# A change to a kernel

A Trainium2 kernel in Tile for eight cores. Each change is traced through the code before it is run; then its result is given, and at the end why.

## The inputs

From the reference program:

~~~python
D_MODEL = 2048
BATCH = 1
SEQ = 256
DEPTH = 2
N_MIXERS = 2
N_LAYERS_A = (DEPTH + N_MIXERS - 1) // N_MIXERS
N_LAYERS_B = DEPTH // N_MIXERS
CHUNK = 64
EPS = 1e-6
A_HEADS = 8
A_DV = D_MODEL // A_HEADS
A_DK = A_DV // 2
A_QK = A_HEADS * A_DK
A_V = A_HEADS * A_DV
A_IN = 2 * A_QK + 2 * A_V + 4 * A_HEADS
B_EXPAND = 128
B_HEADS = D_MODEL // B_EXPAND
B_DK = B_EXPAND
B_DV = D_MODEL // B_HEADS
B_F = B_HEADS * B_DK
B_V = B_HEADS * B_DV
B_IN = 3 * B_F + 2 * B_V
D_FF = 5504
CONV_W = 3
kernel_name = "hybrid_mlstm_hgrn2_convglu_encoder"
_drawn_inputs = setup_float32
def setup_float32(seed: int = 0) -> dict:
    key = jax.random.key(0)
    ks = jax.random.split(key, 20)
    f32 = jnp.float32
    nrm = lambda k, shape, scale: jax.random.normal(k, shape, f32) * scale
    i_bias = -3.0 + 0.1 * jax.random.normal(ks[0], (N_LAYERS_A, 2, A_HEADS), f32)
    f_bias = jnp.linspace(3.0, 6.0, A_HEADS, dtype=f32) + 0.1 * jax.random.normal(ks[1], (N_LAYERS_A, 2, A_HEADS), f32)
    b_gate = jnp.stack([i_bias[:, 0], f_bias[:, 0], i_bias[:, 1], f_bias[:, 1]], axis=1).reshape(N_LAYERS_A, 4 * A_HEADS)
    return {
        "x": jax.random.normal(ks[2], (BATCH, SEQ, D_MODEL), f32),
        "norm_mix_g": 1.0 + nrm(ks[3], (DEPTH, D_MODEL), 0.02),
        "norm_ffn_g": 1.0 + nrm(ks[4], (DEPTH, D_MODEL), 0.02),
        "mlstm_w_in": nrm(ks[5], (N_LAYERS_A, D_MODEL, A_IN), D_MODEL ** -0.5),
        "mlstm_b_gate": b_gate,
        "mlstm_head_g": 1.0 + nrm(ks[6], (N_LAYERS_A, A_V), 0.02),
        "mlstm_w_out": nrm(ks[7], (N_LAYERS_A, A_V, D_MODEL), A_V ** -0.5),
        "hgrn_w_in": nrm(ks[8], (N_LAYERS_B, D_MODEL, B_IN), D_MODEL ** -0.5),
        "hgrn_lb": nrm(ks[9], (DEPTH, B_F), 0.5),
        "hgrn_head_g": 1.0 + nrm(ks[10], (N_LAYERS_B, B_V), 0.02),
        "hgrn_w_out": nrm(ks[11], (N_LAYERS_B, B_V, D_MODEL), B_V ** -0.5),
        "ffn_w_up": nrm(ks[12], (DEPTH, D_MODEL, 2 * D_FF), D_MODEL ** -0.5),
        "ffn_conv_w": nrm(ks[13], (DEPTH, CONV_W, D_FF), CONV_W ** -0.5),
        "ffn_conv_b": nrm(ks[14], (DEPTH, D_FF), 0.02),
        "ffn_w_down": nrm(ks[15], (DEPTH, D_FF, D_MODEL), D_FF ** -0.5),
        "final_g": 1.0 + nrm(ks[16], (D_MODEL,), 0.02),
    }
def setup_float32(seed=0):
    import zlib
    import numpy as np
    out = dict(_drawn_inputs(seed))
    spreads = {}
    factors = {'mlstm_head_g': 3.77,
     'hgrn_head_g': 21.318,
     'ffn_conv_b': 3.556,
     'final_g': 8.444,
     'norm_ffn_g': 3.522}
    for name, (base, spread) in spreads.items():
        noise = np.random.default_rng([zlib.crc32(name.encode()), seed]).standard_normal(out[name].shape)
        drawn = base * np.exp(spread * noise) if base else spread * noise
        out[name] = __import__('jax').numpy.asarray(drawn.astype(out[name].dtype))
    for name, factor in factors.items():
        out[name] = (out[name] * factor).astype(out[name].dtype)
    return out
def setup_inputs():
    return {k: jnp.asarray(v).astype(jnp.bfloat16) for k, v in setup_float32(0).items()}
~~~

## The kernel

This version passes the check below. Parts that the changes do not touch are left out, as marked.

~~~python
import ml_dtypes
import numpy as np
import concourse.bass as bass
from concourse import mybir
ALL = ("core_a", "core_b", "hbm")
G8 = [list(range(8))]
BF = mybir.dt.bfloat16
F32 = mybir.dt.float32
U8 = mybir.dt.uint8
AF = mybir.ActivationFunctionType
ALU = mybir.AluOpType
AX = mybir.AxisListType
T = 256
D = 2048
FF = 688
EPS = 1e-6
HS_LEVELS = [128, 64, 32, 16, 8, 4, 2]
IN_PIECES = [[(0, 128), (128, 256)], [(0, 129), (129, 256)]]
OUT_PIECES = [[(0, 127), (127, 256)], [(0, 128), (128, 256)]]
def input_shard_spec():
    return {
        "norm_ffn_g": (None, ALL),
# ... lines 23 to 46 left out
    cb = np.concatenate([np.eye(128), np.eye(128)[::-1], pre, pre.T] + tmat[0] + tmat[1], axis=1).astype(ml_dtypes.bfloat16)
# ... lines 48 to 65 left out
class Arena:
    serial = 0
    def __init__(self, pool, base, size):
        self.pool, self.base, self.size = pool, base, size
        self.reset()
    def reset(self):
        self.used, self.slots = 0, {}
        Arena.serial += 1
        self.gen = Arena.serial
    def tile(self, shape, dt, name, tag=None, bufs=1):
        key = tag or name
        if key not in self.slots:
            n = 1
            for d in shape[1:]:
                n *= d
            n = (n * {BF: 2, F32: 4, U8: 1}[dt] + 31) // 32 * 32
            self.slots[key] = self.base + self.used
            self.used += n * bufs
            assert self.used <= self.size, (key, self.base, self.used, self.size)
        return self.pool.tile(
            list(shape), dt, name=name, tag=f"{key}_{self.base}_{self.gen}", bufs=bufs, offset=self.slots[key]
        )
def kernel(tc, ins, outs):
    nc = tc.nc
    cb_np, cf_np, um_np = _constants()
    cb_d = nc.inline_tensor(cb_np, name="cb_d")
    cf_d = nc.inline_tensor(cf_np, name="cf_d")
    um_d = nc.inline_tensor(um_np, name="um_d")
    V, S, P, TE, SP = nc.vector, nc.scalar, nc.gpsimd, nc.tensor, nc.sync
    with tc.sbuf_pool(name="sb", bufs=1) as pool, tc.psum_pool(name="ps", bufs=8) as pp:
# ... lines 96 to 105 left out
        def ps(shape=(128, 512), dt=F32):
            return pp.tile(list(shape), dt, name="ps", tag="ps")
        def view(t, off, dims):
            a = t[:]
            return bass.AP(a.tensor, a.offset + off, [list(a.ap[0])] + [list(d) for d in dims])
        def gate(dma, inst):
            tc.add_manual_dep(
                dma.ins,
                inst.ins.name,
                mybir.DependencyInfo(mybir.DependencyClass.Sync, mybir.DependencyReason.DATA),
                reason="load order",
            )
# ... lines 118 to 121 left out
        vr = wp.tile([80, 128], BF, name="vr")
        V.memset(vr[:], 0.0)
        bg = wp.tile([128, 32], BF, name="bg")
# ... lines 125 to 128 left out
        for l in range(2):
            P.dma_start(vr[32 + 15 * l : 47 + 15 * l, :], ins["ffn_conv_w"][l, :, 0:640].rearrange("j (r p) -> j r p", p=128))
        P.dma_start(vr[62:68, 0:48], ins["ffn_conv_w"][:, :, 640:688].rearrange("l j p -> (l j) p"))
        P.dma_start(vr[68:78, :], ins["ffn_conv_b"][:, 0:640].rearrange("l (r p) -> l r p", p=128))
        P.dma_start(vr[78:80, 0:48], ins["ffn_conv_b"][:, 640:688])
        P.dma_start(vr[28:32, :], ins["hgrn_lb"].rearrange("l (r p) -> l r p", p=128))
        P.dma_start(vr[22:24, :], row(ins["final_g"][:], 2))
        P.dma_start(vr[26:28, :], row(ins["hgrn_head_g"][0], 2))
        xt = arenas["wdn"].tile([128, 2, D], BF, name="xt")
        for tt in range(2):
            SP.dma_start(xt[:, tt, :], ins["x"][0, tt * 128 : tt * 128 + 128, :])
        cb = wp.tile([128, 20 * 128], BF, name="cb")
        cf = wp.tile([128, 384 + 258], F32, name="cf")
        um = wp.tile([128, 6 * 256], U8, name="um")
        row = lambda a, n: a.rearrange("(r p) -> r p", p=128)
        vra = wp.tile([16, 128], BF, name="vra")
        SP.dma_start(cb[:, 0:512], cb_d[:, 0:512])
        SP.dma_start(vra[:], row(ins["norm_mix_g"][0], 16))
        pid = SP.partition_id()
        mw = ins["mlstm_w_in"][0].rearrange("(k p) c -> p k c", p=128)
        wvg = rA.tile([128, 16, 288], BF, name="wvg")
        wq = rA.tile([128, 16, 128], BF, name="wq")
        wk = rA.tile([128, 16, 128], BF, name="wk")
        wo = rA.tile([128, 16, 256], BF, name="wo")
        SP.dma_start(wvg[:, :, 256:288], mw[:, :, 6144:6176])
        for kg in range(4):
            k = slice(4 * kg, 4 * kg + 4)
            SP.dma_start(wvg[:, k, 0:256], mw[:, k, bass.ds(2048 + pid * 256, 256)])
        SP.dma_start(wq[:], mw[:, :, bass.ds(pid * 128, 128)])
        SP.dma_start(cf[:], cf_d[:, :])
        SP.dma_start(wk[:], mw[:, :, bass.ds(1024 + pid * 128, 128)])
        for kg in range(2):
            k = slice(8 * kg, 8 * kg + 8)
            SP.dma_start(wo[:, k, :], mw[:, k, bass.ds(4096 + pid * 256, 256)])
        xo = ph.tile([128, 2, 256], BF, name="xo")
        SP.dma_start(xo[:], ins["x"][0, :, bass.ds(pid * 256, 256)].rearrange("(t p) c -> p t c", p=128))
        SP.dma_start(vr[20:22, :], row(ins["norm_mix_g"][1, bass.ds(pid * 256, 256)], 2))
        def load_wout(src, after=None):
            t = arenas["wout"].tile([128, 16, 256], BF, name="wout")
            for kg in range(2):
                k = slice(8 * kg, 8 * kg + 8)
                d = SP.dma_start(t[:, k, :], src.rearrange("(k p) c -> p k c", p=128)[:, k, :])
                if after is not None:
                    gate(d, after)
            return t
        def new_up():
            arenas["wup"].reset()
            t = arenas["wup"].tile([128, 16, 2 * FF], BF, name="wup")
            rem = arenas["wup"].tile([128, 16, 112], BF, name="wrem")
            V.memset(rem[:, :, 48:64], 0.0)
            return t, rem
        def copy_remainders(up):
            t, rem = up
            for half in range(2):
                V.tensor_copy(rem[:, :, half * 64 : half * 64 + 48], t[:, :, half * FF + 640 : half * FF + 688])
        def load_up(t, l, half, kgs=range(4), after=None):
            src = ins["ffn_w_up"][l].rearrange("(k p) c -> p k c", p=128)
            for kg in kgs:
                k = slice(4 * kg, 4 * kg + 4)
                d = SP.dma_start(t[0][:, k, half * FF : half * FF + FF], src[:, k, bass.ds(half * 5504 + pid * FF, FF)])
                if after is not None:
                    gate(d, after)
        def load_down(l, after=None):
            arenas["wdn"].reset()
            t = arenas["wdn"].tile([128, 5, D], BF, name="wdn")
            src = ins["ffn_w_down"][l]
            for m in range(6):
                d = SP.dma_start(t[:, m, :] if m < 5 else wdr[0:48, :], src[m * 128 : min(m * 128 + 128, FF), :])
                if after is not None:
                    gate(d, after)
            return t
# ... lines 200 to 205 left out
        onesb = wp.tile([128, 1], BF, name="onesb")
        V.memset(onesb[:], 1.0)
        onesm = wp.tile([128, 128], BF, name="onesm")
        V.memset(onesm[:], 1.0)
        onesf = wp.tile([128, 256], F32, name="onesf")
        V.memset(onesf[:], 1.0)
        epst = wp.tile([128, 1], F32, name="epst")
        V.memset(epst[:], EPS)
        mhalf = wp.tile([128, 2], F32, name="mhalf")
        V.memset(mhalf[:], -0.5)
        gz = com.tile([128, 2, 2, 2, 2, 2], BF, name="gz")
        V.memset(gz[:], 0.0)
        gT = com.tile([128, 6, T], BF, name="gT")
        V.memset(gT[:, 5, :], 0.0)
        wdr = wp.tile([128, D], BF, name="wdr")
        V.memset(wdr[:], 0.0)
        asb = com.tile([128, 6, 258], BF, name="asb")
        V.memset(asb[:], 0.0)
        v1 = ph.tile([128, 2, 258], BF, name="v1")
        V.memset(v1[:, :, 256:258], 1.0)
        wps = ps()
        for _ in range(36):
            TE.matmul(wps[:, 0:128], onesm[:], onesm[:], start=True, stop=True)
        ga = wp.tile([128, 16], F32, name="ga")
        ga_ps = ps((128, 1024), BF)
        ssq0 = ph.tile([128, 2], F32, name="ssq0")
        junk = arenas["wdn"].tile([128, D], BF, name="junk")
        rs0 = ph.tile([128, 2], F32, name="rs0")
        hn0 = rA.tile([128, 16, T], BF, name="hn0")
        pts = [ps((128, 1024), BF) for _ in range(4)]
        for tt in range(2):
# ... lines 237 to 242 left out
        for tt in range(2):
# ... lines 244 to 252 left out
        vec = wp.tile([128, 80], F32, name="vec")
        col = lambda c, n=1: vec[:, c : c + n]
        hg = wp.tile([128, 4], F32, name="hg")
        lb = wp.tile([128, 2], F32, name="lb")
        oml2 = wp.tile([128, 2], F32, name="oml2")
        omln2 = wp.tile([128, 2], F32, name="omln2")
        lbp = wp.tile([128, 2], F32, name="lbp")
        def small_vectors():
            vt_ps = ps((128, 1024), BF)
            TE.transpose(vt_ps[:, 0:80], vr[:], idb[0:80, 0:80])
            V.tensor_copy(vec[:], vt_ps[:, 0:80])
            V.tensor_scalar(hg[:], col(24, 4), 0.5, None, ALU.mult)
        def lower_bounds():
            V.tensor_tensor(lb[:], col(30, 2), col(28, 2), ALU.subtract)
            S.activation(lb[:], lb[:], AF.Tanh, scale=0.5)
            V.tensor_scalar(lb[:], lb[:], 0.5, 0.5, ALU.mult, ALU.add)
            V.tensor_scalar(oml2[:], lb[:], -0.5, 0.5, ALU.mult, ALU.add)
            V.tensor_scalar(omln2[:], lb[:], 0.5, -0.5, ALU.mult, ALU.add)
            V.tensor_scalar(lbp[:], lb[:], 0.5, 0.5, ALU.mult, ALU.add)
        hT = com.tile([128, 2, T], F32, name="hT")
        def own_residual():
            pt = ps((128, 1024), BF)
            for ft in range(2):
                for tt in range(2):
                    o = ft * 256 + tt * 128
                    TE.transpose(pt[:, o : o + 128], xo[:, tt, ft * 128 : ft * 128 + 128], idb)
            V.tensor_copy(hT[:].rearrange("p f t -> p (f t)"), pt[:, 0:512])
        wout_m = load_wout(ins["mlstm_w_out"][0])
        wup0 = new_up()
        load_up(wup0, 0, 1)
        def warm(n):
            wps = ps()
            for _ in range(n):
                TE.matmul(wps[:, 0:256], onesm[:], cb[:, 0:256], start=True, stop=True)
        def gather(name, src, n, stream):
            w = (n + 15) // 16 * 16
            buf = com.tile([128, 8, 264], BF, name="xch", tag="xch" + stream, bufs=2)
            dst = buf[:, :, 0:n]
            with tc.collective(replica_groups=G8, shared_outs=[dst], sems=1, stream=stream) as cc:
                inc = cc.remote_dma_broadcast_einops(dst, src, remote_sem=cc.sems[0], repeat="R p f -> S p R f")
                cc.wait_inc(cc.sems[0], inc, acquire=[dst])
            return buf
        def alltoall(name, src, n, stream):
            buf = com.tile([128, 8, 264], BF, name="xch", tag="xch" + stream, bufs=2)
            dst = buf[:, :, 0:n]
            with tc.collective(replica_groups=G8, shared_outs=[dst], sems=1, stream=stream) as cc:
                inc = cc.remote_dma_broadcast_einops(dst, src, remote_sem=cc.sems[0], rearrange="R p S f -> S p R f")
                cc.wait_inc(cc.sems[0], inc, acquire=[dst])
            return buf
        def send_h(lo, hi, gcol, stream):
            n = hi - lo
            n0, n1 = min(n, 128), n - 128
            pay = com.tile([128, 264], BF, name="pay", tag="pay" + stream, bufs=2)
            sq = com.tile([128, 2, 130], BF, name="sq", tag="sq" + stream, bufs=2)
            S.activation(sq[:, :, 0:n], hT[:, :, lo:hi], AF.Square)
            sv = pay[:, 2 * n : 2 * n + 4]
            V.memset(sv, 0.0)
            V.tensor_scalar(pay[:, 0:n], hT[:, 0, lo:hi], col(gcol), None, ALU.mult)
            V.tensor_scalar(pay[:, n : 2 * n], hT[:, 1, lo:hi], col(gcol + 1), None, ALU.mult)
            def finish():
                sp_ = ps()
                for ft in range(2):
                    TE.matmul(sp_[0:n0, 0:1], sq[:, ft, 0:n0], onesb[:], start=ft == 0, stop=ft == 1)
                if n1 > 0:
                    for ft in range(2):
                        TE.matmul(sp_[0:n1, 1:2], sq[:, ft, 128:n], onesb[:], start=ft == 0, stop=ft == 1)
                last = None
                for c in range(2 if n1 > 0 else 1):
                    m = n1 if c else n0
                    V.tensor_copy(sv[0:m, 2 * c : 2 * c + 1], sp_[0:m, c : c + 1])
                    last = V.tensor_tensor(
                        sv[0:m, 2 * c + 1 : 2 * c + 2], sp_[0:m, c : c + 1], sv[0:m, 2 * c : 2 * c + 1], ALU.subtract
                    )
                return gather("h", pay[:, 0 : 2 * n + 4], 2 * n + 4, stream), last
            return finish
        arrived = {}
        def token_rstd(buf, n, stream):
            rs = com.tile([128, 2], F32, name="rs", tag="rs" + stream, bufs=2)
            sv = buf[:, :, 2 * n : 2 * n + 4].rearrange("p r (c a) -> p c r a", a=2)
            arrived["h" + stream] = V.tensor_reduce(rs[:], sv, AX.XY, ALU.add)
            V.tensor_scalar(rs[:], rs[:], 1.0 / D, EPS, ALU.mult, ALU.add)
            P.tensor_tensor(rs[:], rs[:], mhalf[:], ALU.pow)
            return rs
        def row_rstd(buf, lo, hi, rbc, stream):
            n = hi - lo
            rs = token_rstd(buf, n, stream)
            dg = com.tile([128, 128], F32, name="dg", tag="dg" + stream, bufs=1)
            n0 = min(n, 128)
            V.tensor_scalar(dg[:], idf, rs[:, 0:1], None, ALU.mult)
            bp = ps()
            TE.matmul(bp[:, 0:n0], onesf[0:n0, 0:128], dg[0:n0, 0:n0], start=True, stop=True)
            if n > 128:
                TE.matmul(bp[:, 128:n], onesf[0 : n - 128, 0:128], rs[0 : n - 128, 1:2], start=True, stop=True)
            S.copy(rbc[:, lo:hi], bp[:, 0:n])
        def out_proj(yall, wout, lo, hi):
            n = hi - lo
            def half(ft):
                op = ps()
                for k in range(16):
                    TE.matmul(
                        op[:, 0:n],
                        wout[:, k, ft * 128 : ft * 128 + 128],
                        yall[:, k // 2, (k % 2) * n : (k % 2) * n + n],
                        start=k == 0,
                        stop=k == 15,
                    )
                V.tensor_tensor(hT[:, ft, lo:hi], hT[:, ft, lo:hi], op[:, 0:n], ALU.add)
            return half
        def mixer_end(yall, wout, gcol, l):
            a, b = [out_proj(yall[j], wout, *IN_PIECES[l][j]) for j in range(2)]
            a(0)
            a(1)
            fa = send_h(*IN_PIECES[l][0], gcol, "A")
            b(0)
            ha, _ = fa()
            b(1)
            fb = send_h(*IN_PIECES[l][1], gcol, "B")
            hb, last = fb()
            warm(13)
            return [ha, hb], last
        def head_stats(num, nseg):
            w = 256 // nseg
            ss = com.tile([128, 2], F32, name="ss", tag="ss", bufs=2)
            jk = ph.tile([128, 256], BF, name="jk", tag="jk", bufs=2)
            for s in range(nseg):
                S.activation(jk[:, s * w : s * w + w], num[:, s * w : s * w + w], AF.Square, accum_out=ss[:, s : s + 1])
            P.tensor_scalar(ss[:, 0:nseg], ss[:, 0:nseg], 1.0 / w, EPS, ALU.mult, ALU.add)
            P.tensor_tensor(ss[:, 0:nseg], ss[:, 0:nseg], mhalf[:, 0:nseg], ALU.pow)
            return ss
        def head_scale(num, ss, nseg):
            w = 256 // nseg
            yn = ph.tile([128, 256], F32, name="yn", tag="yn", bufs=2)
            for s in range(nseg):
                o, i = yn[:, s * w : s * w + w], num[:, s * w : s * w + w]
                if s:
                    S.activation(o, i, AF.Copy, scale=ss[:, s : s + 1])
                else:
                    V.tensor_scalar(o, i, ss[:, s : s + 1], None, ALU.mult)
            return yn
        def head_send(yns, gate, l):
            yps = []
            for j in range(2):
                yp = ps()
                for vt in range(2):
                    TE.transpose(yp[:, vt * 128 : vt * 128 + 128], yns[j][:, vt * 128 : vt * 128 + 128], idf)
                yps.append(yp[:, 0:256].rearrange("p (v t) -> p v t", v=2))
            warm(13)
            out = []
            for p, (lo, hi) in enumerate(IN_PIECES[l]):
                yt = ph.tile([128, 2, 129], BF, name="yt", tag="yt", bufs=2)
                yv = yt[:].rearrange("p v t -> p (v t)")[:, 0 : 2 * (hi - lo)]
                yo = yv.rearrange("p (v t) -> p v t", v=2)
                for j in range(2):
                    a, b = max(lo, j * 128), min(hi, j * 128 + 128)
                    if a < b:
                        V.tensor_tensor(
                            yo[:, :, a - lo : b - lo], yps[j][:, :, a - j * 128 : b - j * 128], gate[:, :, a:b], ALU.mult
                        )
                out.append(gather("y", yv, 2 * (hi - lo), "AB"[p]))
            return out
        def log_sigmoid_parts(dst, src, tmp):
            S.activation(tmp, src, AF.Abs)
            S.activation(tmp, tmp, AF.Exp, scale=-1.0)
            S.activation(tmp, tmp, AF.Ln, bias=1.0)
            V.scalar_tensor_tensor(dst, src, 0.0, tmp, ALU.min, ALU.subtract)
# ... lines 418 to 426 left out
        g4 = ph.tile([128, 2, 4], F32, name="g4")
        mine = lambda a: a.rearrange("p (j h) -> p j h", j=4)[:, :, bass.ds(pidv, 1)]
        for tt in range(2):
# ... lines 430 to 432 left out
        lft = ph.tile([128, 2, 2], F32, name="lft")
        lfs = ph.tile([128, 2, 2], F32, name="lfs")
# ... lines 435 to 445 left out
        for tt in range(2):
# ... lines 447 to 454 left out
        u_t = ph.tile([128, 2, 2], F32, name="u_t")
# ... lines 456 to 461 left out
        rbc0 = ph.tile([128, T], F32, name="rbc0")
        dgs = []
        for tt in range(2):
            dg = com.tile([128, 128], F32, name="dg", tag="dg" + "AB"[tt])
# ... lines 466 to 478 left out
        Br = ph.tile([2, T], F32, name="Br")
        ur = ph.tile([2, T], F32, name="ur")
        Mr = ph.tile([2, T], F32, name="Mr")
        mr = ph.tile([2, T], F32, name="mr")
# ... lines 483 to 486 left out
        mrr = ph.tile([2, T], F32, name="mrr")
# ... lines 488 to 493 left out
        for tt in range(2):
            TE.matmul(prb[:, tt * 128 : tt * 128 + 128], onesf[:, 0:128], dgs[tt][:], start=True, stop=True)
        S.copy(rbc0[:], prb[:, 0:T])
        for tt in range(2):
# ... lines 498 to 503 left out
        for j in range(2):
            dt_ = ph.tile([128, 3, 128], F32, name="dt_", tag="dt_", bufs=2)
            for b, (d, i) in enumerate(blocks[j]):
# ... lines 507 to 510 left out
                else:
                    V.tensor_scalar(dt_[:, b, :], nm, u, 0.0, ALU.add, ALU.min)
            S.activation(dt_[:], dt_[:], AF.Exp)
            dts.append(dt_)
        qs = ph.tile([128, T], BF, name="qs")
        ks = ph.tile([128, T], BF, name="ks")
        V.scalar_tensor_tensor(qs[:], pq[:, 0:T], 128.0**-0.5, rbc0[:], ALU.mult, ALU.mult)
        V.tensor_tensor(ks[:], pk[:, 0:T], rbc0[:], ALU.mult)
        S.preload_act_table_set("gelu_and_others")
        oraw = rA.tile([128, 2, T], F32, name="oraw")
        gate_m = rA.tile([128, 2, T], F32, name="gate_m")
        pqk = ps()
        sTs = [None, None]
        def scores():
            for i in range(2):
                TE.matmul(pqk[:, i * 256 : i * 256 + 256], ks[:, i * 128 : i * 128 + 128], qs[:], start=True, stop=True)
            for j in range(2):
                sT = sTs[j] = ph.tile([128, 3, 128], BF, name="sT", tag="sT", bufs=2)
                for b, (d, i) in enumerate(blocks[j]):
                    o = i * 256 + j * 128
                    V.tensor_tensor(sT[:, b, :], dts[j][:, b, :], pqk[:, o : o + 128], ALU.mult)
        em_t = ph.tile([128, 2, 2], F32, name="em_t")
        def floors():
            ptm = ps()
            for d in range(2):
                for tt in range(2):
                    c = d * 2 + tt
                    TE.matmul(
                        ptm[:, c : c + 1], (mr, mrr)[d][:, tt * 128 : tt * 128 + 128], sel[0:2, 256 + d : 257 + d], start=True, stop=True
                    )
            V.tensor_scalar(em_t[:].rearrange("p d t -> p (d t)"), ptm[:, 0:4], -1.0, 85.0, ALU.mult, ALU.min)
            S.activation(em_t[:], em_t[:], AF.Exp)
        pns = [[None, None], [None, None]]
        def attend_m(j):
            for d in range(2):
                bl = [b for b in range(3) if blocks[j][b][0] == d]
                pn = pns[j][d] = ps()
                for n_, b in enumerate(bl):
                    TE.matmul(
                        pn[:, 0:257], sTs[j][:, b, :], v1[:, blocks[j][b][1], 0:257], start=n_ == 0, stop=n_ == len(bl) - 1
                    )
        stats = []
        ysums = []
        def divide():
            rr = ph.tile([128, 2, 2], F32, name="rr")
            ysums.extend(ph.tile([128, 256], F32, name=f"ysum{j}") for j in range(2))
            for j in range(2):
                for d in range(2):
                    S.activation(rr[:, d, j : j + 1], pns[j][d][:, 256:257], AF.Abs)
            V.tensor_tensor(rr[:], rr[:], em_t[:], ALU.max)
            V.reciprocal(rr[:], rr[:])
            for j in range(2):
                S.activation(ysums[j][:], pns[j][0][:, 0:256], AF.Copy, scale=rr[:, 0, j : j + 1])
                V.scalar_tensor_tensor(ysums[j][:], pns[j][1][:, 0:256], rr[:, 1, j : j + 1], ysums[j][:], ALU.mult, ALU.add)
            stats.extend(head_stats(ysums[j], 1) for j in range(2))
        def attend_all():
            attend_m(1)
            divide()
# ... lines 569 to 578 left out
        for vt in range(2):
            V.tensor_scalar(gate_m[:, vt, :], oraw[:, vt, :], 1.0, hg[:, vt : vt + 1], ALU.add, ALU.mult)
            yns.append(head_scale(ysums[vt], stats[vt], 1))
        warm(18)
        yall = head_send(yns, gate_m, 0)
        own_residual()
        lower_bounds()
        dve_guard.__exit__(None, None, None)
        hall, sent = mixer_end(yall, wout_m, 16, 0)
        def ffn(l, wup, wdn_box, hall, gcol, loads_at):
            up = wup
            wup, wrem = up
            rbc = com.tile([128, T], F32, name="rbc", tag="rbc", bufs=2)
            vsb = ph.tile([128, 6, T], BF, name="vsb", tag="vsb")
            def rhs(j, k):
                n = IN_PIECES[l][j][1] - IN_PIECES[l][j][0]
                return hall[j][:, k // 2, (k % 2) * n : (k % 2) * n + n]
            for j, (lo, hi) in enumerate(IN_PIECES[l]):
                for m in range(5):
                    pu = ps()
                    for k in range(16):
                        c0 = FF + m * 128
                        TE.matmul(pu[:, 0 : hi - lo], wup[:, k, c0 : c0 + 128], rhs(j, k), start=k == 0, stop=k == 15)
                    S.copy(vsb[:, m, lo:hi], pu[:, 0 : hi - lo])
                    if m == 2:
                        row_rstd(hall[j], lo, hi, rbc, "AB"[j])
                        if j == 1:
                            loads_at("hB")
            copy_remainders(up)
            wdn = wdn_box[0]
            behind = []
            for j, (lo, hi) in enumerate(IN_PIECES[l]):
# ... lines 611 to 613 left out
                for m in range(6):
# ... lines 615 to 622 left out
                    c1 = ph.tile([128, 130], F32, name="c1", tag="c1", bufs=3)
                    gl = ph.tile([128, 130], BF, name="gl", tag="gl", bufs=3)
                    def w(t_):
                        if t_ < 3:
                            c = 32 + (l * 3 + t_) * 5 + m if m < 5 else 62 + l * 3 + t_
                        else:
                            c = 68 + l * 5 + m if m < 5 else 78 + l
                        return vec[0:np_, c : c + 1]
# ... lines 631 to 636 left out
                    def glu(gl=gl, c=c, np_=np_, m=m, olo=olo, ohi=ohi):
                        S.activation(gl[0:np_, 0 : ohi - olo], c, AF.Gelu)
                        V.tensor_tensor(gT[0:np_, m, olo:ohi], gl[0:np_, 0 : ohi - olo], vsb[0:np_, m, olo:ohi], ALU.mult)
                    behind.append(glu)
            behind.pop()()
            def down(j, between={}):
                lo, hi = OUT_PIECES[l][j]
                n = hi - lo
                ys = ph.tile([128, 8, 258], BF, name="ys", tag="ys" + "AB"[j])
                for R in range(8):
                    pd = ps()
                    for ft in range(2):
                        f0 = (2 * R + ft) * 128
                        for k in range(6):
                            TE.matmul(
                                pd[:, ft * n : ft * n + n],
                                wdn[:, k, f0 : f0 + 128] if k < 5 else wdr[:, f0 : f0 + 128],
                                gT[:, k, lo:hi],
                                start=k == 0,
                                stop=k == 5,
                            )
                    last = (S.copy if R % 2 else V.tensor_copy)(ys[:, R, 0 : 2 * n], pd[:, 0 : 2 * n])
                    if R in between:
                        between[R]()
                return alltoall("rs", ys[:, :, 0 : 2 * n], 2 * n, "AB"[j]), last
            def reduce(rec, j):
                lo, hi = OUT_PIECES[l][j]
                n = hi - lo
                pr = ps()
                for R in range(8):
                    TE.matmul(pr[:, 0 : 2 * n], idb, rec[:, R, 0 : 2 * n], start=R == 0, stop=R == 7)
                red = ph.tile([128, 2, 130], F32, name="red", tag="red" + "AB"[j])
                for ft in range(2):
                    arrived["rs" + "AB"[j]] = V.tensor_tensor(red[:, ft, 0:n], pr[:, ft * n : ft * n + n], rbc[:, lo:hi], ALU.mult)
                V.tensor_tensor(hT[:, :, lo:hi], hT[:, :, lo:hi], red[:, :, 0:n], ALU.add)
                return send_h(lo, hi, gcol, "AB"[j])
            fins = {}
            recA, _ = down(0)
            def step_a():
                fins["A"] = reduce(recA, 0)
                loads_at("rsA")
            def step_a2():
                fins["hA"], _ = fins["A"]()
            recB, last = down(1, {3: step_a, 6: step_a2} if l == 0 else {3: step_a})
            if l:
                step_a2()
            ha = fins["hA"]
            warm(13)
            def step_b1():
                fins["B"] = reduce(recB, 1)
            return ha, step_b1, lambda: fins["B"]()
        hw = ins["hgrn_w_in"][0].rearrange("(k p) c -> p k c", p=128)
        rA.reset()
        whg = [rA.tile([128, 16, 256], BF, name=f"whg{j}") for j in range(5)]
        def load_hgrn(j, after=None):
            for kg in range(2):
                k = slice(8 * kg, 8 * kg + 8)
                d = SP.dma_start(whg[j][:, k, :], hw[:, k, bass.ds(j * 2048 + pid * 256, 256)])
                if after is not None:
                    gate(d, after)
        ph.reset()
        wdn_box = []
        def loads_at(point):
            if point == "hB":
                load_up(wup0, 0, 0, after=arrived["hB"])
                wdn_box.append(load_down(0))
                SP.dma_start(cb[:, 512:], cb_d[:, 512:])
                SP.dma_start(um[:], um_d[:, :])
                for j in (3, 4, 2):
                    load_hgrn(j)
        hA, b1, b2 = ffn(0, wup0, wdn_box, hall, 20, loads_at)
        ph.reset()
        rbc = com.tile([128, T], F32, name="rbc", tag="rbc", bufs=2)
        fsb = ph.tile([128, 2, 2, T], F32, name="fsb")
        QQ = ph.tile([128, 2, 2, T], BF, name="QQ")
        KK = ph.tile([128, 2, 2, T], BF, name="KK")
        vTt = ph.tile([128, 2, T], BF, name="vTt")
        graw = ph.tile([128, 2, T], F32, name="graw")
        hall = [hA, None]
        gth = ph.tile([128, 2, T], F32, name="gth")
        lgf = ph.tile([128, 2, 2, T], F32, name="lgf")
        fdec = ph.tile([128, 2, 2, T], BF, name="fdec")
# ... lines 719 to 732 left out
        def project(j, hooks):
            pend = []
            for n_, (g, h) in enumerate([(g, h) for g in (3, 4, 2, 0, 1) for h in range(2)]):
                pend.append(in_proj(j, g, h))
                if n_ == 1:
                    row_rstd(hall[j], *OUT_PIECES[0][j], rbc, "AB"[j])
                if n_:
                    while pend:
                        pend.pop(0)()
                if n_ in hooks:
                    hooks[n_]()
        def forget(j):
            lo, hi = OUT_PIECES[0][j]
            S.activation(fsb[:, :, :, lo:hi], fsb[:, :, :, lo:hi], AF.Tanh, scale=0.5)
            for h in range(2):
                (P if h else V).tensor_scalar(
                    KK[:, :, h, lo:hi], fsb[:, :, h, lo:hi], omln2[:, h : h + 1], oml2[:, h : h + 1], ALU.mult, ALU.add
                )
        def log_forget(j):
            lo, hi = OUT_PIECES[0][j]
            S.activation(gth[:, :, lo:hi], graw[:, :, lo:hi], AF.Tanh, scale=0.5)
            S.preload_act_table_set("natural_log_exp_and_others")
            for h in range(2):
                f = fsb[:, :, h, lo:hi]
                S.activation(lgf[:, :, h, lo:hi], f, AF.Ln, bias=lbp[:, h : h + 1], scale=oml2[:, h : h + 1])
                P.tensor_scalar(fdec[:, :, h, lo:hi], f, oml2[:, h : h + 1], lbp[:, h : h + 1], ALU.mult, ALU.add)
                P.tensor_scalar(gth[:, h, lo:hi], gth[:, h, lo:hi], hg[:, 2 + h : 3 + h], hg[:, 2 + h : 3 + h], ALU.mult, ALU.add)
            if j == 0:
                S.preload_act_table_set("gelu_and_others")
        def queries(j):
            lo, hi = OUT_PIECES[0][j]
            V.tensor_copy(QQ[:, 1, :, lo:hi], QQ[:, 0, :, lo:hi])
        def second_piece():
            hall[1], _ = b2()
        LH = ph.tile([128, 8, 128], BF, name="LH")
        LL = ph.tile([128, 8, 128], BF, name="LL")
        def split_logs():
            for d in range(2):
                pl = ps()
                for h in range(2):
                    for half in range(2):
                        c = h * 2 + half
                        TE.transpose(pl[:, c * 128 : c * 128 + 128], lgf[:, d, h, half * 128 : half * 128 + 128], idf)
                lh = LH[:, d * 4 : d * 4 + 4, :].rearrange("p a b -> p (a b)")
                S.copy(lh, pl[:])
                V.tensor_tensor(LL[:, d * 4 : d * 4 + 4, :].rearrange("p a b -> p (a b)"), pl[:], lh, ALU.subtract)
        def loads_a():
            for j in (0, 1):
                load_hgrn(j, after=arrived["hA"] if j == 0 else None)
            b1()
        def loads_b():
            weights["wout"] = load_wout(ins["hgrn_w_out"][0], after=arrived["hB"])
            weights["wup"] = new_up()
            load_up(weights["wup"], 1, 1)
            load_up(weights["wup"], 1, 0)
# ... lines 788 to 799 left out
        wout_h, wup1 = weights["wout"], weights["wup"]
        def values():
            pvt = ps((128, 1024), BF)
            for tt in range(2):
                for h in range(2):
                    c = tt * 2 + h
                    TE.transpose(pvt[:, c * 128 : c * 128 + 128], vTt[:, h, tt * 128 : tt * 128 + 128], idb)
            V.tensor_copy(vtk[:].rearrange("p a b c -> p (a b c)"), pvt[:, 0:512])
# ... lines 808 to 811 left out
        def decays(li):
            hs = levels[li]
            E = Es[hs] = rE.tile([128, 1024], BF, name="E", tag="E", bufs=4)
# ... lines 815 to 824 left out
        def weigh(li):
# ... lines 826 to 828 left out
            W = Ws[hs] = rB.tile([128, 1024], BF, name="W", tag="W", bufs=4)
# ... lines 830 to 892 left out
        AT = rB.tile([128, 8, 128], BF, name="AT")
        Gc = rB.tile([128, 256], BF, name="Gc")
        vtk = rB.tile([128, 2, 2, 128], BF, name="vtk")
        gate_h = rB.tile([128, 2, T], F32, name="gate_h")
        pyg = rB.tile([128, 2, T], F32, name="pyg")
        AT128 = ph.tile([128, 4, 128], BF, name="AT128")
# ... lines 899 to 903 left out
        for li, hs in enumerate(levels):
# ... lines 905 to 908 left out
            if ahead and hs > 1:
                decays(ahead.pop(0))
        warm(4)
        for i in range(4):
            (S.copy if i == 1 else V.tensor_copy)(
                AT[i * 32 : i * 32 + 32, :, i * 32 : i * 32 + 32],
                Gc[i * 32 : i * 32 + 32, :].rearrange("p (c t) -> p c t", c=8),
            )
        py = ps()
        for j in range(2):
            for h in range(2):
                o = py[:, h * 256 + j * 128 : h * 256 + j * 128 + 128]
                d = 0 if j == 1 else 1
                TE.matmul(o, vtk[:, 1 - j, h, :], AT128[:, d * 2 + h, :], start=True, stop=False)
                TE.matmul(o, vtk[:, j, h, :], AT[:, h * 2 + j, :], start=False, stop=False)
                TE.matmul(o, vtk[:, j, h, :], AT[:, 4 + h * 2 + j, :], start=False, stop=True)
        pyv = py[:].rearrange("p (h t) -> p h t", h=2)
        sqy = ph.tile([128, 2, T], BF, name="sqy", tag="LH")
        rsy = ph.tile([128, 2, T], F32, name="rsy", tag="lgf")
        pss = [ps(), ps()]
        for p, (lo, hi) in enumerate(IN_PIECES[1]):
            S.activation(sqy[:, :, lo:hi], pyv[:, :, lo:hi], AF.Square)
            V.tensor_tensor(pyg[:, :, lo:hi], pyv[:, :, lo:hi], gate_h[:, :, lo:hi], ALU.mult)
        yall = []
        for p, (lo, hi) in enumerate(IN_PIECES[1]):
            n = hi - lo
            sv = pss[p][:, 0 : 2 * n].rearrange("p (h t) -> p h t", h=2)
            TE.matmul(sv, onesm[:], sqy[:, :, lo:hi], start=True, stop=True)
            S.activation(rsy[:, :, lo:hi], sv, AF.Ln, bias=epst[:], scale=1.0 / 128)
            S.activation(rsy[:, :, lo:hi], rsy[:, :, lo:hi], AF.Exp, scale=-0.5)
            yt = ph.tile([128, 2, 129], BF, name="yt", tag="yt", bufs=2)
            yv = yt[:].rearrange("p v t -> p (v t)")[:, 0 : 2 * n]
            V.tensor_tensor(yv.rearrange("p (v t) -> p v t", v=2), pyg[:, :, lo:hi], rsy[:, :, lo:hi], ALU.mult)
            yall.append(gather("y", yv, 2 * n, "AB"[p]))
        S.preload_act_table_set("gelu_and_others")
        warm(22)
        hall, _ = mixer_end(yall, wout_h, 18, 1)
        ph.reset()
        wdn_box = []
        def loads_at1(point):
            if point == "hB":
                wdn_box.append(load_down(1, after=arrived["hB"]))
        hA, b1, b2 = ffn(1, wup1, wdn_box, hall, 22, loads_at1)
        rA.reset()
        def finish(j, buf):
            lo, hi = OUT_PIECES[1][j]
            n = hi - lo
            rs = token_rstd(buf, n, "AB"[j])
            ob = rA.tile([128, D], BF, name="ob", tag="ob", bufs=2)
            for q, (c0, c1) in enumerate(((0, 1024), (1024, 1792), (1792, 2048))):
                pt = ps((128, 1024), BF)
                for m in range(c0 // 128, c1 // 128):
                    TE.transpose(pt[:, m * 128 - c0 : m * 128 - c0 + 128], buf[:, m // 2, (m % 2) * n : (m % 2) * n + n], idb)
                o = ob[:, c0:c1]
                if q == 1:
                    S.activation(o, pt[:, 0 : c1 - c0], AF.Copy, scale=rs[:, 0:1])
                else:
                    V.tensor_scalar(o, pt[:, 0 : c1 - c0], rs[:, 0:1], None, ALU.mult)
                if q == 0:
                    SP.dma_start(outs[0][0, lo:hi, 0:1024], ob[:, 0:1024])
            S.dma_start(outs[0][0, lo:hi, 1024:2048], ob[:, 1024:2048])
        warm(10)
        b1()
        finish(0, hA)
        hB, _ = b2()
        warm(18)
        finish(1, hB)
        order_guard.__exit__(None, None, None)
~~~

## The check

Each version is built for the chip and then run in the instruction-level simulator with its race detector on. The run must end, and the outputs must be finite and agree with the reference within bounds. A version can fail by a data race, a semaphore race, a deadlock, NaN or inf, wrong values, a read of memory that it has not written, or a refusal by the build. The simulator fills memory that was never written with NaN and refuses most reads of bytes that still belong to an earlier tile. Tile gives a tile its slot at its first write; tiles of one tag take their slots in the order in which the code first writes them, while other ready work may be reordered; a deadlock over slots is found when the kernel is built.

## Change 1, to the kernel above

~~~diff
--- before.py
+++ after.py
@@ -135,15 +135,15 @@
         P.dma_start(vr[22:24, :], row(ins["final_g"][:], 2))
         P.dma_start(vr[26:28, :], row(ins["hgrn_head_g"][0], 2))
         xt = arenas["wdn"].tile([128, 2, D], BF, name="xt")
-        for tt in range(2):
-            SP.dma_start(xt[:, tt, :], ins["x"][0, tt * 128 : tt * 128 + 128, :])
         cb = wp.tile([128, 20 * 128], BF, name="cb")
         cf = wp.tile([128, 384 + 258], F32, name="cf")
         um = wp.tile([128, 6 * 256], U8, name="um")
         row = lambda a, n: a.rearrange("(r p) -> r p", p=128)
         vra = wp.tile([16, 128], BF, name="vra")
-        SP.dma_start(cb[:, 0:512], cb_d[:, 0:512])
+        SP.dma_start(cb[:, 0:128], cb_d[:, 0:128])
         SP.dma_start(vra[:], row(ins["norm_mix_g"][0], 16))
+        for tt in range(2):
+            SP.dma_start(xt[:, tt, :], ins["x"][0, tt * 128 : tt * 128 + 128, :])
         pid = SP.partition_id()
         mw = ins["mlstm_w_in"][0].rearrange("(k p) c -> p k c", p=128)
         wvg = rA.tile([128, 16, 288], BF, name="wvg")
@@ -155,6 +155,7 @@
             k = slice(4 * kg, 4 * kg + 4)
             SP.dma_start(wvg[:, k, 0:256], mw[:, k, bass.ds(2048 + pid * 256, 256)])
         SP.dma_start(wq[:], mw[:, :, bass.ds(pid * 128, 128)])
+        SP.dma_start(cb[:, 128:512], cb_d[:, 128:512])
         SP.dma_start(cf[:], cf_d[:, :])
         SP.dma_start(wk[:], mw[:, :, bass.ds(1024 + pid * 128, 128)])
         for kg in range(2):
@@ -180,7 +181,7 @@
         def copy_remainders(up):
             t, rem = up
             for half in range(2):
-                V.tensor_copy(rem[:, :, half * 64 : half * 64 + 48], t[:, :, half * FF + 640 : half * FF + 688])
+                S.copy(rem[:, :, half * 64 : half * 64 + 48], t[:, :, half * FF + 640 : half * FF + 688])
         def load_up(t, l, half, kgs=range(4), after=None):
             src = ins["ffn_w_up"][l].rearrange("(k p) c -> p k c", p=128)
             for kg in kgs:
@@ -304,11 +305,11 @@
             n0, n1 = min(n, 128), n - 128
             pay = com.tile([128, 264], BF, name="pay", tag="pay" + stream, bufs=2)
             sq = com.tile([128, 2, 130], BF, name="sq", tag="sq" + stream, bufs=2)
-            S.activation(sq[:, :, 0:n], hT[:, :, lo:hi], AF.Square)
-            sv = pay[:, 2 * n : 2 * n + 4]
+            sv = pay[:, 2 * n : 2 * n + 2]
             V.memset(sv, 0.0)
-            V.tensor_scalar(pay[:, 0:n], hT[:, 0, lo:hi], col(gcol), None, ALU.mult)
-            V.tensor_scalar(pay[:, n : 2 * n], hT[:, 1, lo:hi], col(gcol + 1), None, ALU.mult)
+            def part(ft):
+                S.activation(sq[:, ft, 0:n], hT[:, ft, lo:hi], AF.Square)
+                V.tensor_scalar(pay[:, ft * n : ft * n + n], hT[:, ft, lo:hi], col(gcol + ft), None, ALU.mult)
             def finish():
                 sp_ = ps()
                 for ft in range(2):
@@ -316,22 +317,22 @@
                 if n1 > 0:
                     for ft in range(2):
                         TE.matmul(sp_[0:n1, 1:2], sq[:, ft, 128:n], onesb[:], start=ft == 0, stop=ft == 1)
-                last = None
-                for c in range(2 if n1 > 0 else 1):
-                    m = n1 if c else n0
-                    V.tensor_copy(sv[0:m, 2 * c : 2 * c + 1], sp_[0:m, c : c + 1])
-                    last = V.tensor_tensor(
-                        sv[0:m, 2 * c + 1 : 2 * c + 2], sp_[0:m, c : c + 1], sv[0:m, 2 * c : 2 * c + 1], ALU.subtract
-                    )
-                return gather("h", pay[:, 0 : 2 * n + 4], 2 * n + 4, stream), last
-            return finish
+                V.tensor_copy(sv[0:n0, 0:1], sp_[0:n0, 0:1])
+                if n1 > 0:
+                    V.tensor_copy(sv[0:n1, 1:2], sp_[0:n1, 1:2])
+                return gather("h", pay[:, 0 : 2 * n + 2], 2 * n + 2, stream)
+            return part, finish
         arrived = {}
-        def token_rstd(buf, n, stream):
+        def token_rstd(buf, n, stream, on_act=False):
             rs = com.tile([128, 2], F32, name="rs", tag="rs" + stream, bufs=2)
-            sv = buf[:, :, 2 * n : 2 * n + 4].rearrange("p r (c a) -> p c r a", a=2)
-            arrived["h" + stream] = V.tensor_reduce(rs[:], sv, AX.XY, ALU.add)
-            V.tensor_scalar(rs[:], rs[:], 1.0 / D, EPS, ALU.mult, ALU.add)
-            P.tensor_tensor(rs[:], rs[:], mhalf[:], ALU.pow)
+            sv = buf[:, :, 2 * n : 2 * n + 2].rearrange("p r c -> p c r")
+            arrived["h" + stream] = V.tensor_reduce(rs[:], sv, AX.X, ALU.add)
+            if on_act:
+                S.activation(rs[:], rs[:], AF.Ln, scale=1.0 / D, bias=epst[:])
+                S.activation(rs[:], rs[:], AF.Exp, scale=-0.5)
+            else:
+                V.tensor_scalar(rs[:], rs[:], 1.0 / D, EPS, ALU.mult, ALU.add)
+                P.tensor_tensor(rs[:], rs[:], mhalf[:], ALU.pow)
             return rs
         def row_rstd(buf, lo, hi, rbc, stream):
             n = hi - lo
@@ -344,7 +345,7 @@
             if n > 128:
                 TE.matmul(bp[:, 128:n], onesf[0 : n - 128, 0:128], rs[0 : n - 128, 1:2], start=True, stop=True)
             S.copy(rbc[:, lo:hi], bp[:, 0:n])
-        def out_proj(yall, wout, lo, hi):
+        def out_proj(yall, wout, lo, hi, part):
             n = hi - lo
             def half(ft):
                 op = ps()
@@ -357,19 +358,19 @@
                         stop=k == 15,
                     )
                 V.tensor_tensor(hT[:, ft, lo:hi], hT[:, ft, lo:hi], op[:, 0:n], ALU.add)
+                part(ft)
             return half
         def mixer_end(yall, wout, gcol, l):
-            a, b = [out_proj(yall[j], wout, *IN_PIECES[l][j]) for j in range(2)]
+            (pa, fa), (pb, fb) = [send_h(*IN_PIECES[l][j], gcol, "AB"[j]) for j in range(2)]
+            a, b = [out_proj(yall[j], wout, *IN_PIECES[l][j], (pa, pb)[j]) for j in range(2)]
             a(0)
             a(1)
-            fa = send_h(*IN_PIECES[l][0], gcol, "A")
             b(0)
-            ha, _ = fa()
+            ha = fa()
             b(1)
-            fb = send_h(*IN_PIECES[l][1], gcol, "B")
-            hb, last = fb()
-            warm(13)
-            return [ha, hb], last
+            hb = fb()
+            warm(6)
+            return [ha, hb]
         def head_stats(num, nseg):
             w = 256 // nseg
             ss = com.tile([128, 2], F32, name="ss", tag="ss", bufs=2)
@@ -516,7 +517,7 @@
         ks = ph.tile([128, T], BF, name="ks")
         V.scalar_tensor_tensor(qs[:], pq[:, 0:T], 128.0**-0.5, rbc0[:], ALU.mult, ALU.mult)
         V.tensor_tensor(ks[:], pk[:, 0:T], rbc0[:], ALU.mult)
-        S.preload_act_table_set("gelu_and_others")
+        S.preload_act_table_set("exp_and_others")
         oraw = rA.tile([128, 2, T], F32, name="oraw")
         gate_m = rA.tile([128, 2, T], F32, name="gate_m")
         pqk = ps()
@@ -583,8 +584,9 @@
         yall = head_send(yns, gate_m, 0)
         own_residual()
         lower_bounds()
+        S.preload_act_table_set("gelu_and_others")
         dve_guard.__exit__(None, None, None)
-        hall, sent = mixer_end(yall, wout_m, 16, 0)
+        hall = mixer_end(yall, wout_m, 16, 0)
         def ffn(l, wup, wdn_box, hall, gcol, loads_at):
             up = wup
             wup, wrem = up
@@ -604,7 +606,8 @@
                         row_rstd(hall[j], lo, hi, rbc, "AB"[j])
                         if j == 1:
                             loads_at("hB")
-            copy_remainders(up)
+                    if m == 4 and j == 1:
+                        copy_remainders(up)
             wdn = wdn_box[0]
             behind = []
             for j, (lo, hi) in enumerate(IN_PIECES[l]):
@@ -666,20 +669,20 @@
                 for R in range(8):
                     TE.matmul(pr[:, 0 : 2 * n], idb, rec[:, R, 0 : 2 * n], start=R == 0, stop=R == 7)
                 red = ph.tile([128, 2, 130], F32, name="red", tag="red" + "AB"[j])
+                part, finish = send_h(lo, hi, gcol, "AB"[j])
                 for ft in range(2):
                     arrived["rs" + "AB"[j]] = V.tensor_tensor(red[:, ft, 0:n], pr[:, ft * n : ft * n + n], rbc[:, lo:hi], ALU.mult)
-                V.tensor_tensor(hT[:, :, lo:hi], hT[:, :, lo:hi], red[:, :, 0:n], ALU.add)
-                return send_h(lo, hi, gcol, "AB"[j])
+                    V.tensor_tensor(hT[:, ft, lo:hi], hT[:, ft, lo:hi], red[:, ft, 0:n], ALU.add)
+                    part(ft)
+                return finish
             fins = {}
             recA, _ = down(0)
             def step_a():
                 fins["A"] = reduce(recA, 0)
                 loads_at("rsA")
             def step_a2():
-                fins["hA"], _ = fins["A"]()
-            recB, last = down(1, {3: step_a, 6: step_a2} if l == 0 else {3: step_a})
-            if l:
-                step_a2()
+                fins["hA"] = fins["A"]()
+            recB, last = down(1, {3: step_a, 4: step_a2})
             ha = fins["hA"]
             warm(13)
             def step_b1():
@@ -763,7 +766,7 @@
             lo, hi = OUT_PIECES[0][j]
             V.tensor_copy(QQ[:, 1, :, lo:hi], QQ[:, 0, :, lo:hi])
         def second_piece():
-            hall[1], _ = b2()
+            hall[1] = b2()
         LH = ph.tile([128, 8, 128], BF, name="LH")
         LL = ph.tile([128, 8, 128], BF, name="LL")
         def split_logs():
@@ -914,21 +917,28 @@
                 AT[i * 32 : i * 32 + 32, :, i * 32 : i * 32 + 32],
                 Gc[i * 32 : i * 32 + 32, :].rearrange("p (c t) -> p c t", c=8),
             )
-        py = ps()
-        for j in range(2):
-            for h in range(2):
-                o = py[:, h * 256 + j * 128 : h * 256 + j * 128 + 128]
+        pyv = []
+        for p, (lo, hi) in enumerate(IN_PIECES[1]):
+            py = ps()
+            n = hi - lo
+            for j in range(2):
+                a, b = max(lo, j * 128), min(hi, j * 128 + 128)
+                if a >= b:
+                    continue
+                c = slice(a - j * 128, b - j * 128)
                 d = 0 if j == 1 else 1
-                TE.matmul(o, vtk[:, 1 - j, h, :], AT128[:, d * 2 + h, :], start=True, stop=False)
-                TE.matmul(o, vtk[:, j, h, :], AT[:, h * 2 + j, :], start=False, stop=False)
-                TE.matmul(o, vtk[:, j, h, :], AT[:, 4 + h * 2 + j, :], start=False, stop=True)
-        pyv = py[:].rearrange("p (h t) -> p h t", h=2)
+                for h in range(2):
+                    o = py[:, h * n + a - lo : h * n + b - lo]
+                    TE.matmul(o, vtk[:, 1 - j, h, :], AT128[:, d * 2 + h, c], start=True, stop=False)
+                    TE.matmul(o, vtk[:, j, h, :], AT[:, h * 2 + j, c], start=False, stop=False)
+                    TE.matmul(o, vtk[:, j, h, :], AT[:, 4 + h * 2 + j, c], start=False, stop=True)
+            pyv.append(py[:, 0 : 2 * n].rearrange("p (h t) -> p h t", h=2))
         sqy = ph.tile([128, 2, T], BF, name="sqy", tag="LH")
         rsy = ph.tile([128, 2, T], F32, name="rsy", tag="lgf")
         pss = [ps(), ps()]
         for p, (lo, hi) in enumerate(IN_PIECES[1]):
-            S.activation(sqy[:, :, lo:hi], pyv[:, :, lo:hi], AF.Square)
-            V.tensor_tensor(pyg[:, :, lo:hi], pyv[:, :, lo:hi], gate_h[:, :, lo:hi], ALU.mult)
+            S.activation(sqy[:, :, lo:hi], pyv[p], AF.Square)
+            V.tensor_tensor(pyg[:, :, lo:hi], pyv[p], gate_h[:, :, lo:hi], ALU.mult)
         yall = []
         for p, (lo, hi) in enumerate(IN_PIECES[1]):
             n = hi - lo
@@ -941,8 +951,8 @@
             V.tensor_tensor(yv.rearrange("p (v t) -> p v t", v=2), pyg[:, :, lo:hi], rsy[:, :, lo:hi], ALU.mult)
             yall.append(gather("y", yv, 2 * n, "AB"[p]))
         S.preload_act_table_set("gelu_and_others")
-        warm(22)
-        hall, _ = mixer_end(yall, wout_h, 18, 1)
+        warm(16)
+        hall = mixer_end(yall, wout_h, 18, 1)
         ph.reset()
         wdn_box = []
         def loads_at1(point):
@@ -953,24 +963,22 @@
         def finish(j, buf):
             lo, hi = OUT_PIECES[1][j]
             n = hi - lo
-            rs = token_rstd(buf, n, "AB"[j])
+            rs = token_rstd(buf, n, "AB"[j], on_act=True)
             ob = rA.tile([128, D], BF, name="ob", tag="ob", bufs=2)
-            for q, (c0, c1) in enumerate(((0, 1024), (1024, 1792), (1792, 2048))):
+            for q, (c0, c1) in enumerate(((0, 640), (640, 1024), (1024, 1664), (1664, 2048))):
                 pt = ps((128, 1024), BF)
                 for m in range(c0 // 128, c1 // 128):
                     TE.transpose(pt[:, m * 128 - c0 : m * 128 - c0 + 128], buf[:, m // 2, (m % 2) * n : (m % 2) * n + n], idb)
                 o = ob[:, c0:c1]
-                if q == 1:
+                if q % 2:
                     S.activation(o, pt[:, 0 : c1 - c0], AF.Copy, scale=rs[:, 0:1])
+                    (S if q == 3 else SP).dma_start(outs[0][0, lo:hi, c1 - 1024 : c1], ob[:, c1 - 1024 : c1])
                 else:
                     V.tensor_scalar(o, pt[:, 0 : c1 - c0], rs[:, 0:1], None, ALU.mult)
-                if q == 0:
-                    SP.dma_start(outs[0][0, lo:hi, 0:1024], ob[:, 0:1024])
-            S.dma_start(outs[0][0, lo:hi, 1024:2048], ob[:, 1024:2048])
-        warm(10)
+        S.preload_act_table_set("natural_log_exp_and_others")
+        finish(0, hA)
         b1()
-        finish(0, hA)
-        hB, _ = b2()
+        hB = b2()
         warm(18)
         finish(1, hB)
         order_guard.__exit__(None, None, None)
~~~

### Trace

1. Hunks in order.
 - The `xt` loads move behind `cb[:, 0:128]` and `vra`; `cb[:, 128:512]` loads after `wq`.
 - `copy_remainders` moves from V to S and is called at `m == 4 and j == 1`.
 - `send_h`: the tail of `pay` shrinks from 4 to 2 columns; squares and scaling go into `part(ft)`; `finish` returns only the buffer.
 - `token_rstd` reduces 2 columns over 8 ranks and gains an Ln/Exp path.
 - `out_proj` calls `part`; `mixer_end` opens both sends first.
 - Table preloads change; `warm` counts change.
 - `reduce` splits by `ft`; `step_a2` runs at R=4 in both layers.
 - `py` becomes two PSUM tiles, by piece.
 - The final `finish` uses four chunks and runs before `b1()`.

2. Loads. `cb[:, 0:128]` and `cb[:, 128:512]` together cover the old 0:512, and `loads_at("hB")` still loads 512 onward. Does any reader come in program order before the second part? In the printed code between the two loads nothing reads `cb`. `warm`, which reads `cb[:, 0:256]`, and every transpose by `idb` come later, so Tile records the read after the write. `xt` keeps its slot, and `junk` in the same arena is written later. `row` is used before its printed definition in the P loads; that is unchanged, and an earlier definition would lie in lines left out.

3. `copy_remainders` on S. It copies bf16 SBUF to SBUF, which ScalarE may do. It reads both halves of `t`. In layer 0 half 0 is loaded by `load_up(wup0, 0, 0, after=arrived["hB"])` inside `loads_at("hB")`, at j=1, m=2. The call now stands at j=1, m=4, which is later, so the load is recorded as the writer. Columns 48:64 of `rem` come from the memset in `new_up`. Can S now wait in a ring? S waits for SP loads gated on a V `tensor_reduce` that comes before it; the reduce waits for the gather of `hall[1]`, which was sent in `mixer_end`. Nothing in that chain needs a later S instruction.

4. Payload layout. For n=129: data 0:258, `sv` 258:260, gather width 260. For n=128: `sv` 256:258. For n=127: `sv` 254:256. All fit 264. `V.memset(sv, 0.0)` writes all 128 partitions of both columns; `part(0)` and `part(1)` write 0:n and n:2n. For n=127, n0=127, so row 127 stays 0. For n=129, n1=1 and `sv[0:1, 1:2]` gets the 129th token. For n=128, column 1 stays 0. Every byte sent is written.

5. Are both parts run before `finish` in every caller? `mixer_end`: a(0), a(1) call part 0 and 1 of A before `fa()`; b(0), b(1) precede `fb()`. `reduce` loops ft=0,1 before returning `finish`. `sq` halves are written by the same calls. Both `pay` tiles now take slots early by their memsets, but the tags are per stream with bufs=2, so the earlier payload of each stream is unaffected.

6. Reduction. The view `p r c -> p c r` is [128, 2, 8] with the rank innermost; `AX.X` gives [128, 2], matching `rs`. The low part of the sum is dropped: each of 8 partial sums of 256 squares is rounded to bf16, at most about 2^-9 relative, and the reciprocal root halves that to about 0.1%. The payload itself carries rounding of that size per element. This does not look like a failure of bounds set for bf16 work. The two-element rounding is a `tensor_copy`, not an accumulation into bf16.

7. On the S path, `Ln(rs/D + epst)` then `Exp(-0.5·)` equals the power -0.5. Zero column 1 gives Ln(1e-6), about -13.8, then about 1000: finite, and never read in `finish`, which uses `rs[:, 0:1]`. `epst` is set to EPS early.

8. Return shapes. `fins["hA"] = fins["A"]()`, `hall[1] = b2()`, `hB = b2()`, `hall = mixer_end(...)` all match a single buffer or list. `sent` has no printed reader; lines left out are said to be untouched.

9. `step_a2` at R=4. `between` runs `step_a` at 3, filling `fins["A"]`, then `step_a2` at 4, so `ha = fins["hA"]` exists in both layers. Slot of the gather: xchA order is y, h, rec, new h with bufs=2, so the new h takes the old h slot, whose readers (`rhs` matmuls and `row_rstd`) precede `down`. On peers the same holds, and the collective takes `shared_outs`. PSUM: `pr` and `sp_` take slots between `pd` tiles, and each `pd` is copied out before `between` is called; no holder waits on a later tile.

10. `py` by piece. IN_PIECES[1] is (0,129),(129,256). p=0, n=129: j=0 a=0, b=128, c=0:128, o=h·129+0..128; j=1 a=128, b=129, c=0:1, o=h·129+128, one column. p=1, n=127: j=0 has a=129≥128 and is skipped; j=1 c=1:128, o=h·127..+127. All 258 and 254 columns are written. Several groups share a bank: does a later start clear an earlier sum? The Trainium skill states that first_mm clears the bits of the bank, not the data; each group of three ends before the next starts, so nothing is later accumulated. AT from column 1 starts 2 bytes in, a multiple of the bf16 size. `pyv[p]` shapes are [128, 2, n], matching the slices. Live tiles are two `py` plus two `pss`, below 8.

11. Preloads. The layer-0 stretch now has exp; the skill lists tanh in that set, and the back end puts a load before an activation that needs one. gelu is preloaded before the FFN. At the end, Square, Copy, Ln and Exp remain; no Gelu follows.

12. Final `finish`. Chunks 640, 384, 640, 384 are 5, 3, 5, 3 transposes; the widest is 1280 bytes in a 2 KiB bank. Stores: q=1 sends 0:1024, q=3 sends 1024:2048, each after both writers. Running it before `b1()`: it waits for hA, which every core sends at R=4 before recB, so no core waits on another's later step. `b1` uses recB in xchB, untouched by `rA.reset()`.

13. Left out in whole or part: `_constants`, parts of `ffn` and the level code; nothing rests on them. The riskiest new access is the shortened tail read by `token_rstd`, closed by `V.memset(sv, 0.0)` over both columns and the gather of 2n+2. No fault was found; the forecast is a pass, with a small residue for rounding of the sums.

Verdict before the run: it passes the check (chance of passing: 88 in 100).

### Result

The version passed the check.

## Why change 1 passed

A near version produced NaN or inf:

~~~text
concourse.bass_interp.WorkerFailure: Worker process crashed during simulation: 2 (exit code 1), 3 (exit code 1), 7 (exit code 1), 8 (exit code 1)
Worker 2 raised bass_rust.NonfiniteError: pay_650 has 1 nan elements, 0.0030048076923076925%
(The other workers' errors are in this exception's `raised`, and on stderr.)
~~~

From that version to this one:

~~~diff
--- before.py
+++ after.py
@@ -306,6 +306,6 @@
             pay = com.tile([128, 264], BF, name="pay", tag="pay" + stream, bufs=2)
             sq = com.tile([128, 2, 130], BF, name="sq", tag="sq" + stream, bufs=2)
-            sv = pay[:, 2 * n : 2 * n + 4].bitcast(F32)
-            V.memset(pay[:, 2 * n : 2 * n + 4], 0.0)
+            sv = pay[:, 2 * n : 2 * n + 2]
+            V.memset(sv, 0.0)
             def part(ft):
                 S.activation(sq[:, ft, 0:n], hT[:, ft, lo:hi], AF.Square)
@@ -321,10 +321,10 @@
                 if n1 > 0:
                     V.tensor_copy(sv[0:n1, 1:2], sp_[0:n1, 1:2])
-                return gather("h", pay[:, 0 : 2 * n + 4], 2 * n + 4, stream)
+                return gather("h", pay[:, 0 : 2 * n + 2], 2 * n + 2, stream)
             return part, finish
         arrived = {}
         def token_rstd(buf, n, stream, on_act=False):
             rs = com.tile([128, 2], F32, name="rs", tag="rs" + stream, bufs=2)
-            sv = buf[:, :, 2 * n : 2 * n + 4].bitcast(F32).rearrange("p r c -> p c r")
+            sv = buf[:, :, 2 * n : 2 * n + 2].rearrange("p r c -> p c r")
             arrived["h" + stream] = V.tensor_reduce(rs[:], sv, AX.X, ALU.add)
             if on_act:
~~~

The easiest place to break was the tail of `pay`, a tile declared `BF` whose columns up to and including that tail are sent by `gather`. The near version put fp32 sums there through `pay[:, 2 * n : 2 * n + 4].bitcast(F32)`. Each fp32 sum then fills two bf16 elements, and its low half is arbitrary mantissa bits. When those bits have all exponent bits set and a nonzero fraction, that half reads as a bf16 NaN, although the fp32 number is finite.

The message fits this. One element at 0.0030048076923076925% means 33280 elements, which is 128 × 260, and 260 = 2n + 4 for n = 128 counted in bf16. So the check counted bf16 elements of the slice that is sent. Which of the four tail columns held it is not printed.

This version has `sv = pay[:, 2 * n : 2 * n + 2]` with no bitcast. `V.tensor_copy(sv[0:n0, 0:1], sp_[0:n0, 0:1])` converts each sum to a real bf16 number, and `V.memset(sv, 0.0)` fills the rest. The receiver reads the same two columns as bf16. The deciding rule, that the sent slice must hold no NaN when read in the dtype in which it is sent, here bf16, is read from the message and its element count. On a chip the near version's bytes would likely have been harmless (not run).

The trace in hindsight. The forecast was right. Steps 4 and 6 decided it: every sent column is written, and the sums enter by a rounding `tensor_copy` into bf16. One number in step 6 is false: bf16 keeps 8 significant bits, so rounding to nearest errs by up to about 2^-8 relative, not 2^-9, and the reciprocal root brings that to about 0.2%, not 0.1%; the forecast does not change. Recounted: widths 260, 258 and 256 for n = 129, 128 and 127; 258 and 254 columns in the two `py` tiles; 5, 3, 5 and 3 transposes. Step 6's tolerance was a guess, "does not look like a failure", which the pass settles for these inputs. Step 9's "On peers the same holds" was asserted rather than traced; the run raised no race there. Step 13's "nothing rests on them" is too strong for left-out lines as a whole: steps 2 and 8 lean on some, for `row` and for readers of `sent`.

To carry over. When a payload's statistics change format, check that every element sent is finite when read in the dtype in which the slice is sent, since fp32 values bitcast into a bf16 tile and sent as bf16 can show a NaN in their low halves.
